# A change to a kernel

A Trainium2 kernel in Tile. Each change is traced through the code before it is run; then its result is given, and at the end why.

## The inputs

From the reference program:

~~~python
D_MODEL = 1024
BATCH = 1
SEQ = 2048
DEPTH = 1
DEC_BATCH = 1
DEC_SEQ = 32
PAST_LEN = 1024
CHUNK = 64
N_PAST_CHUNKS = 8
N_BAND = N_PAST_CHUNKS + 1
D_CONV = D_MODEL // 2
D_ATT = D_MODEL - D_CONV
HEAD_DIM = 64
N_HEADS = D_ATT // HEAD_DIM
CONV_W = 3
REL_CLIP = 128
N_REL = 2 * REL_CLIP + 1
D_PLE = 256
EPS = 1e-6
SPLITS = (D_CONV, D_CONV, D_CONV, D_CONV, D_ATT, D_ATT, D_ATT, D_ATT)
D_IN = sum(SPLITS)
kernel_name = "hybrid_conv_chunkattn_streaming_step"
_first_inputs = setup_inputs
_narrow_inputs = setup_inputs
_drawn_inputs = setup_inputs
def setup_inputs(seed: int = 0) -> dict:
    key = jax.random.key(seed)
    ks = jax.random.split(key, 20)
    kv_win = min(N_PAST_CHUNKS * CHUNK, PAST_LEN)
    f32 = jnp.float32
    nrm = lambda k, shape, s: jax.random.normal(k, shape, f32) * s
    return {
        "x_prompt": nrm(ks[0], (BATCH, SEQ, D_MODEL), 1.0),
        "x_sample": nrm(ks[1], (DEC_BATCH, DEC_SEQ, D_MODEL), 1.0),
        "cache_k": nrm(ks[2], (DEPTH, DEC_BATCH, kv_win, N_HEADS, HEAD_DIM), 1.0),
        "cache_v": nrm(ks[3], (DEPTH, DEC_BATCH, kv_win, N_HEADS, HEAD_DIM), 1.0),
        "state_conv": nrm(ks[4], (DEPTH, DEC_BATCH, CONV_W - 1, D_CONV), 1.0),
        "p_prompt": nrm(ks[5], (DEPTH, BATCH, SEQ, D_PLE), 1.0),
        "p_sample": nrm(ks[6], (DEPTH, DEC_BATCH, DEC_SEQ, D_PLE), 1.0),
        "norm_in": 1.0 + nrm(ks[7], (DEPTH, D_MODEL), 0.02),
        "w_in": nrm(ks[8], (DEPTH, D_MODEL, D_IN), D_MODEL ** -0.5),
        "conv_w": nrm(ks[9], (DEPTH, CONV_W, D_CONV), CONV_W ** -0.5),
        "rel_bias": nrm(ks[10], (DEPTH, N_HEADS, N_REL), 0.5),
        "norm_conv": 1.0 + nrm(ks[11], (DEPTH, D_CONV), 0.02),
        "norm_att": 1.0 + nrm(ks[12], (DEPTH, D_ATT), 0.02),
        "w_out": nrm(ks[13], (DEPTH, D_CONV + D_ATT, D_MODEL), (D_CONV + D_ATT) ** -0.5),
        "ple_norm": 1.0 + nrm(ks[14], (DEPTH, D_MODEL), 0.02),
        "w_ple_gate": nrm(ks[15], (DEPTH, D_MODEL, D_MODEL), D_MODEL ** -0.5),
        "w_ple_proj": nrm(ks[16], (DEPTH, D_PLE, D_MODEL), D_PLE ** -0.5),
        "final_norm": 1.0 + nrm(ks[17], (D_MODEL,), 0.02),
    }
def setup_inputs(seed=0):
    import zlib
    import numpy as np
    out = dict(_first_inputs(seed))
    spreads = {}
    factors = {}
    for name, (base, spread) in spreads.items():
        noise = np.random.default_rng([zlib.crc32(name.encode()), seed]).standard_normal(out[name].shape)
        drawn = base * np.exp(spread * noise) if base else spread * noise
        out[name] = __import__('jax').numpy.asarray(drawn.astype(out[name].dtype))
    for name, factor in factors.items():
        out[name] = (out[name] * factor).astype(out[name].dtype)
    return out
def setup_inputs(seed=0):
    out = dict(_narrow_inputs(seed))
    wider = {'norm_conv': 6.74, 'norm_att': 6.78, 'ple_norm': 12.0, 'final_norm': 3.23}
    for name, times in wider.items():
        mean = out[name].mean()
        out[name] = (mean + times * (out[name] - mean)).astype(out[name].dtype)
    return out
def setup_inputs(seed=0):
    import zlib
    import numpy as np
    out = dict(_drawn_inputs(seed))
    spreads = {}
    factors = {}
    for name, (base, spread) in spreads.items():
        noise = np.random.default_rng([zlib.crc32(name.encode()), seed]).standard_normal(out[name].shape)
        drawn = base * np.exp(spread * noise) if base else spread * noise
        out[name] = __import__('jax').numpy.asarray(drawn.astype(out[name].dtype))
    for name, factor in factors.items():
        out[name] = (out[name] * factor).astype(out[name].dtype)
    return out
~~~

## The kernel

This version passes the check below. Parts that the changes do not touch are left out, as marked.

~~~python
from contextlib import ExitStack
import concourse.bass as bass
import concourse.tile as tile
from concourse import mybir
from concourse._compat import with_exitstack
from concourse.masks import make_identity
F32 = mybir.dt.float32
F32R = mybir.dt.float32r
AF = mybir.ActivationFunctionType
ALU = mybir.AluOpType
PSUM = bass.MemoryType.PSUM
D = 1024
T = 2048
S = 32
TT = T + S
DC = 512
H = 8
HD = 64
KW = 512
DP = 256
EPS = 1e-6
CLIP = 128
BIG = 1e30
KT = 8
C0 = T
S0 = T + KW
NKEY = T + KW + S
NKT = (NKEY + 127) // 128
QPAD = T + 128
CHUNKS = [(0, 256), (256, 384), (640, 512), (1152, 512), (1664, 416)]
NCH = len(CHUNKS)
NX = TT // 128 + 1
XO = [2 * KT * o for o, _ in CHUNKS]
O_WS = [2 * KT * TT, 2 * KT * TT + 4096]
O_K1 = [0, 7360]
O_K2 = [2592, 9952]
O_Q = [5184, 12544]
O_V = 14720
O_Z = 20096
O_WO = 22176
O_PT = [O_WS[0], O_WS[0] + 1536, O_WS[1] + 4096, O_WS[1]]
GRW = O_WS[1] + 4096 + 1536
GFW = 9896
WO_AT = ([O_WO + 512 * i for i in range(21)] + [O_WS[0] + 3072 + 512 * i for i in range(2)]
         + [O_WS[1] + 1536 + 512 * i for i in range(5)])
WO_LATE = [15360, 15872, 1024, 1536]
O_Y, O_YH, O_YL, O_X1H, O_X1L, O_P = 0, 3072, 8192, 6144, 9216, 21504
_used = {o // 512 for o in WO_LATE} | {
    o // 512 + i for o in (O_Y, O_YH, O_YL, O_X1H, O_X1L) for i in range(2)}
W2_AT = ([512 * i for i in range(42) if i not in _used]
         + [O_WS[0] + 512 * i for i in range(6)]
         + [O_WS[1] + 512 * i for i in range(3)] + [O_WS[1] + 4096 + 512 * i for i in range(3)])
@with_exitstack
def hybrid_encoder_kernel(
    ctx: ExitStack, tc: tile.TileContext,
    x_prompt, x_sample, cache_k, cache_v, state_conv, p_prompt, p_sample, norm_in, w_in, conv_w,
    rel_bias, norm_conv, norm_att, w_out, ple_norm, w_ple_gate, w_ple_proj, final_norm,
    y_prompt, y_sample, k_prompt, v_prompt, conv_prompt, k_sample, v_sample, conv_sample,
):
    nc = tc.nc
    act, dve, pool, pe, sp = nc.scalar, nc.vector, nc.gpsimd, nc.tensor, nc.sync
    xp, xs = x_prompt[0], x_sample[0]
    pp, pps = p_prompt[0, 0], p_sample[0, 0]
    ck = cache_k[0, 0].rearrange("t h d -> t (h d)")
    cv = cache_v[0, 0].rearrange("t h d -> t (h d)")
# ... lines 66 to 70 left out
    ctx.enter_context(tc.manual_schedule())
    qs = tc.dram_tile((2, DC, TT), F32, name="qs")
    kd = tc.dram_tile((2, DC, NKEY), F32, name="kd")
    vd = tc.dram_tile((NKT * 128, H, 2, HD), F32, name="vd")
    zd = tc.dram_tile((DC, TT), F32, name="zd")
    yd = tc.dram_tile((2 * DC, TT), F32, name="yd")
    wd = [tc.dram_tile((18 * 128, D), F32, name=f"wd{i}") for i in range(2)]
    ext = tc.dram_tile((H, 768), F32, name="ext")
    ext2 = tc.dram_tile((H, 128, 768), F32, name="ext2")
    const = ctx.enter_context(tc.tile_pool(name="const", bufs=1))
    pspool = ctx.enter_context(tc.tile_pool(name="pspool", bufs=1, space=PSUM))
    ident = const.tile([128, 128], F32, name="ident")
    cT = const.tile([128, 44], F32, name="cT")
    mhalf = const.tile([128, 2], F32, name="mhalf")
    ones = const.tile([128, 2], F32, name="ones")
    SM = const.tile([128, 56], F32, name="SM")
    GR = const.tile([128, GRW], F32R, name="GR")
    GF = const.tile([128, GFW], F32, name="GF")
    PS = pspool.tile([128, 8, 512], F32, name="PS")
    def R(off, *shape):
        n = 1
        for s in shape:
            n *= s
        v = GR[:, off:off + n]
        return v if len(shape) == 1 else v.rearrange("p (a b) -> p a b", a=shape[0])
    def G(off, *shape):
        n = 1
        for s in shape:
            n *= s
        v = GF[:, off:off + n]
        return v if len(shape) == 1 else v.rearrange("p (a b) -> p a b", a=shape[0])
    class Ring:
        def __init__(self, items):
            self.items, self.n = items, 0
        def __call__(self):
            self.n += 1
            return self.items[(self.n - 1) % len(self.items)]
    smalls, at = {}, 0
    for nm, w, b in (("mx", 1, 6), ("sm", 1, 6), ("rs", 1, 6), ("ss", 1, 3), ("rv", 1, 3),
                     ("r", 1, 3), ("rcv", 2, 2), ("rc", 2, 2), ("s2", 1, 2), ("r2v", 1, 2),
                     ("r2", 1, 3), ("s3", 1, 2), ("r3v", 1, 2), ("r3", 1, 2)):
        smalls[nm] = Ring([SM[:, at + w * i:at + w * (i + 1)] for i in range(b)])
        at += w * b
    def small(name):
        return smalls[name]()
    def rstd(ss, n, name, rows=slice(0, 128), mean_on=None, w=1):
        t, out = small(name + "v"), small(name)
        (mean_on or pool).tensor_scalar(t[rows], ss[rows], 1.0 / n, EPS, ALU.mult, ALU.add)
        pool.tensor_tensor(out[rows], t[rows], mhalf[rows, 0:w], ALU.pow)
        return out
    Xh = [R(XO[c], KT, n) for c, (_, n) in enumerate(CHUNKS)]
    Xl = [R(XO[c] + KT * n, KT, n) for c, (_, n) in enumerate(CHUNKS)]
    WS = [(R(o, KT, 256), R(o + 2048, KT, 256)) for o in O_WS]
    RAW = G(7716, KT, 256)
    xt_r = Ring([G(i * 1024, 1024) for i in range(3)])
    junk = G(3072, 1024)
    U = G(0, T + S + 4)
    HS, SZ, T1, T2 = (G(2084 + 512 * i, 512) for i in range(4))
    hi_r = Ring([G(4132, 512), G(5156, 512)])
    lo_r = Ring([G(4644, 512), G(5668, 512)])
    KR, KO = G(6180, 512), G(6692, 4, 128)
    vhl_r = Ring([G(6180, 512), G(6692, 512)])
    za_r = Ring([G(6180, 512), G(6692, 512)])
    VR = G(4132, 256)
    LW = G(7204, 512)
    psm = Ring([0, 1, 2, 3, 4])
    pst = Ring([5, 6, 7])
    def cols(kind, i):
        return DC * "hBCzqkva".index(kind) + 128 * i
# ... lines 140 to 144 left out
    NS = len(slots)
    def load_w(s):
        if s >= NS:
            return
        (k0, i0), (k1, i1) = slots[s]
        if k0 == k1:
            c = cols(k0, i0)
            sp.dma_start(RAW, win[:, c:c + 256].rearrange("(k p) n -> p k n", p=128))
        else:
            for j, (kk, ii) in enumerate(slots[s]):
                c = cols(kk, ii)
                sp.dma_start(RAW[:, :, j * 128:(j + 1) * 128],
                             win[:, c:c + 128].rearrange("(k p) n -> p k n", p=128))
    def split_w(s, ks_=range(KT)):
        if s >= NS:
            return
        wh, wl = WS[s % 2]
        for k in ks_:
            if s == 0 and k % 2:
                dve.tensor_scalar(wh[:, k], RAW[:, k], cT[:, k:k + 1], None, ALU.mult)
            else:
                act.activation(wh[:, k], RAW[:, k], AF.Copy, scale=cT[:, k:k + 1])
            dve.scalar_tensor_tensor(wl[:, k], RAW[:, k], cT[:, k:k + 1],
                                     wh[:, k].bitcast(F32), ALU.mult, ALU.subtract)
    xts = {}
    def rows_of(i):
        return 128 if i < T // 128 else S
    def load_x(i):
        if i >= NX:
            return
        t = xt_r()
        n = rows_of(i)
        sp.dma_start(t[:n], xp[i * 128:i * 128 + n] if i < T // 128 else xs)
        xts[i] = t
    cst = G(7204, 128)[0:44]
    load_x(0)
    for r, n, src in ((0, 8, norm_in[0]), (8, 4, norm_conv[0]), (12, 4, norm_att[0]),
                      (16, 8, ple_norm[0])):
# ... lines 183 to 191 left out
    def norm_x(i):
        if i >= NX:
            return
        n = rows_of(i)
        t = xts[i]
        ss = small("ss")
        act.activation(junk[:n], t[:n], AF.Square, accum_out=ss[:n])
        r = rstd(ss, D, "r", slice(0, n))
        pool.tensor_scalar(t[:n], t[:n], r[:n], 1.0, ALU.mult, ALU.mult)
    def tr_x(i):
# ... lines 202 to 205 left out
        for h in range(2):
# ... lines 207 to 212 left out
            dve.tensor_tensor(Xl[c][:, 4 * h:4 * h + 4, o:o + n], ps[:, :, 0:n],
                              hi.bitcast(F32), ALU.subtract)
    def products(out, wh, wl, xh, xl, ks_=range(KT)):
        for k in ks_:
            pe.matmul(out, wh(k), xh(k), start=(k == ks_[0]), stop=False)
            pe.matmul(out, wh(k), xl(k), start=False, stop=False)
            pe.matmul(out, wl(k), xh(k), start=False, stop=(k == ks_[-1]))
    def block(s, j, c, bank=None):
        wh, wl = WS[s % 2]
        ps = PS[:, psm() if bank is None else bank, 0:CHUNKS[c][1]]
        js = slice(j * 128, (j + 1) * 128)
        products(ps, lambda k: wh[:, k, js], lambda k: wl[:, k, js],
                 lambda k: Xh[c][:, k, :], lambda k: Xl[c][:, k, :])
        return ps
    def split_store(ps, dst, i, spans, scale):
        n = ps.shape[-1]
        hi, lo = hi_r(), lo_r()
        act.activation(hi[:, :n].bitcast(F32R), ps, AF.Copy, scale=scale)
        dve.scalar_tensor_tensor(lo[:, :n].bitcast(F32R), ps, scale, hi[:, :n], ALU.mult,
                                 ALU.subtract)
        for b, v in enumerate((hi, lo)):
            for o, w, t0 in spans:
                sp.dma_start(dst[b, i * 128:(i + 1) * 128, t0:t0 + w], v[:, o:o + w])
# ... lines 236 to 259 left out
    def release():
        while held:
            held.pop(0)()
    def split_v(dst_r, src, rows, r0, h0):
        vhl = vhl_r().rearrange("p (h a d) -> p h a d", h=4, a=2)
        p4 = src.rearrange("p (h d) -> p h d", h=4)
        act.activation(vhl[rows, :, 0, :].bitcast(F32R), p4[rows], AF.Copy)
        dve.tensor_tensor(vhl[rows, :, 1, :].bitcast(F32R), p4[rows], vhl[rows, :, 0, :],
                          ALU.subtract)
        sp.dma_start(vd[r0:r0 + rows.stop - rows.start, h0:h0 + 4], vhl[rows])
# ... lines 270 to 272 left out
        t0, n = CHUNKS[c]
# ... lines 274 to 286 left out
    def add_weight(m, n):
# ... lines 288 to 293 left out
        def load():
            sp.dma_start(LW, src[:, n * 512:(n + 1) * 512])
        def work():
            hi, lo = hi_r(), lo_r()
            sc = 1.0 if g is None else cT[:, g:g + 1]
            act.activation(hi.bitcast(F32R), LW, AF.Copy, scale=sc)
            dve.scalar_tensor_tensor(lo.bitcast(F32R), LW, sc, hi, ALU.mult, ALU.subtract)
            for d, v in zip(wd, (hi, lo)):
                sp.dma_start(d[m * 128:(m + 1) * 128, n * 512:(n + 1) * 512], v)
        todo.append((load, work))
    def add_cache_k(m):
        def load():
            sp.dma_start(LW, ck[m * 128:(m + 1) * 128])
        def work():
            ps = PS[:, pst()]
            for c in range(4):
                pe.transpose(ps[:, c * 128:(c + 1) * 128], LW[:, c * 128:(c + 1) * 128], ident)
            hi, lo = hi_r(), lo_r()
            act.activation(hi.bitcast(F32R), ps, AF.Copy)
            dve.tensor_tensor(lo.bitcast(F32R), ps, hi, ALU.subtract)
            for b, v in enumerate((hi, lo)):
                sp.dma_start(
                    kd[b, :, C0 + m * 128:C0 + (m + 1) * 128].rearrange("(c p) t -> p c t", p=128),
                    v.rearrange("p (c t) -> p c t", c=4))
        todo.append((load, work))
    def add_cache_v(m):
        def load():
            sp.dma_start(LW, cv[m * 128:(m + 1) * 128])
        def work():
            for g in range(2):
                split_v(None, LW[:, g * 256:(g + 1) * 256], slice(0, 128), C0 + m * 128, 4 * g)
        todo.append((load, work))
    loaded = [False]
    def background():
        if loaded[0]:
            todo.pop(0)[1]()
        loaded[0] = bool(todo)
        if todo:
            todo[0][0]()
    K1, K2 = ([R(o, NKEY) for o in oo] for oo in (O_K1, O_K2))
    Q = [R(o, QPAD) for o in O_Q]
    V = R(O_V, NKT, 256)
    Z = R(O_Z, TT).bitcast(F32)
    NPT = 2
    PT = [[R(O_PT[2 * i + j], 6, 256) for j in range(2)] for i in range(NPT)]
    BIAS = {(p, h): G((4224 if p % 2 == 0 else 1024) + 640 * h, 640) for p in range(4) for h in range(2)}
    p_r = Ring([G(o, 640) for o in (5504, 6144, 6784, 2304, 2944, 3584)])
    y_r = Ring([G(0, 256), G(256, 256)])
    OWN, OFF = G(512, 256), G(768, 256)
    s_r = Ring([0, 2])
    t_r = Ring([4, 5, 6])
    def load_piece(p, r, part=None):
        if p >= 4:
            return
        t0, kn, qn = (512 * r, 512, 512) if r < 4 else (T, KW + S, S)
        if part != "z":
            for h in range(2):
                rows = slice((2 * p + h) * HD, (2 * p + h + 1) * HD)
                sp.dma_start(Q[h][:, t0:t0 + qn].bitcast(F32), qs[:, rows, t0:t0 + qn])
                for b, K in enumerate((K1[h], K2[h])):
                    sp.dma_start(K[:, t0:t0 + kn].bitcast(F32),
                                 kd[b, rows, t0:t0 + kn].unsqueeze(0).to_broadcast([2, HD, kn]))
            m0, m1 = (4 * r, 4 * r + 4) if r < 4 else (16, NKT)
            sp.dma_start(
                V[:, m0:m1, :].bitcast(F32),
                vd[m0 * 128:m1 * 128, 2 * p:2 * p + 2].rearrange("(m t) h a d -> t m (h a d)", t=128))
        if part != "kqv":
            sp.dma_start(Z[:, t0:t0 + qn], zd[p * 128:(p + 1) * 128, t0:t0 + qn])
    def load_bias(p):
        if p >= 4:
            return
        for h in range(2):
            t = BIAS[p, h]
            base = ext2[2 * p + h:2 * p + h + 1]
            sp.dma_start(t, bass.AP(tensor=base.tensor, offset=base.offset + 127,
                                    ap=[[767, 128], [1, 640]]))
    def mask_bias(p):
        if p >= 4:
            return
        for h in range(2):
            t = BIAS[p, h]
            pool.memset(t[0:64, 576:640], BIG)
            pool.memset(t[64:128, 0:64], BIG)
    def init_pt(i, j):
        for b in (1, 2):
            act.activation(PT[i][j].rearrange("p m q -> p (m q)")[:, b * 128:(b + 1) * 128],
                           ident, AF.Copy, scale=0.0)
    def init_q():
        for h in range(2):
            act.activation(Q[h][:, TT:QPAD], ident[:, 0:QPAD - TT], AF.Copy, scale=0.0)
    WO = {}
    for k in range(8):
        for b in range(2):
            for n in range(2):
                i = 4 * k + 2 * b + n
                WO[b, k, n] = R((WO_AT + WO_LATE)[i], 512)
    def load_w2(w, m, k, b, n):
        sp.dma_start(w[b, k, n].bitcast(F32),
                     wd[b][(m + k) * 128:(m + k + 1) * 128, n * 512:(n + 1) * 512])
    def load_wo(k):
        for b in range(2):
            for n in range(2):
                load_w2(WO, 0, k, b, n)
    slot_of = [0, 2, 3, 4, 5, 1]
    steps = [(p, m, h) for p in range(4) for m in range(9) for h in range(2)]
    live, pending = {}, {}
    def units(m):
        if m == 8:
            return [(0, T, T, NKEY, 0)]
        out = []
        for a in range(2):
            t = 2 * m + a
            k0 = max(0, t - 4)
            out.append((a, t * 128, k0 * 128, (t + 1) * 128, (k0 - (t - 4)) * 128))
        return out
    def emit_s(n):
        p, m, h = steps[n]
        got = []
        for a, q0, k0, k1, b0 in units(m):
            w = k1 - k0
            nb = 2 if w > 512 else 1
            hw = w // nb
            bank = s_r()
            ps = PS[:, bank:bank + 2, :]
            for kk, K in enumerate((K1[h], K2[h])):
                for b in range(nb):
                    pe.matmul(ps[:, b, 0:hw], Q[h][:, q0:q0 + 128],
                              K[:, k0 + b * hw:k0 + (b + 1) * hw], start=(kk == 0),
                              stop=(kk == 1))
            P = p_r()
            mx, sm, rs = small("mx"), small("sm"), small("rs")
            rows = slice(0, 128) if m < 8 else slice(0, S)
            pr = P[rows, b0:b0 + w]
            br = BIAS[p, h][rows, b0:b0 + w]
            got.append((P, pr, mx, sm, rs, rows, w, ps[rows, 0:nb, 0:hw], br, nb))
        live[n] = got
    def emit_max(n, a):
        if n >= len(steps) or a >= len(live[n]):
            return
        P, pr, mx, sm, rs, rows, w, ps, br, nb = live[n][a]
        dve.tensor_tensor_reduce(
            pr.rearrange("p (b c) -> p b c", b=nb), ps, br.rearrange("p (b c) -> p b c", b=nb),
            1.0, 3e38, ALU.add, ALU.min, mx[rows])
    def emit_exp(n, a):
        if n >= len(steps) or a >= len(live[n]):
            return
        P, pr, mx, sm, rs, rows, w = live[n][a][:7]
        act.activation(pr, pr, AF.Exp, bias=mx[rows], scale=-1.0, accum_out=sm[rows])
    def emit_norm(n, a):
        if n >= len(steps) or a >= len(live[n]):
            return
        P, pr, mx, sm, rs, rows, w = live[n][a][:7]
        dve.reciprocal(rs[rows], sm[rows])
        pool.tensor_scalar(pr, pr, rs[rows], 1.0, ALU.mult, ALU.mult)
        if steps[n][1] == 8:
            pool.memset(P[rows, w:640], 0.0)
    def soft(n, work=()):
        hi_lo = [w[j] for w in work for j in range(2)] + [lambda: None] * (6 - 2 * len(work))
        emit_max(n, 0)
        hi_lo[0]()
        emit_exp(n, 0)
        hi_lo[1]()
        emit_max(n, 1)
        hi_lo[2]()
        emit_exp(n, 1)
        hi_lo[3]()
        emit_norm(n, 0)
        hi_lo[4]()
        emit_norm(n, 1)
        hi_lo[5]()
    def emit_t(n):
        p, m, h = steps[n]
        got = live.pop(n)
        hi, lo = PT[n % NPT]
        p_min = max(0, 4 - 2 * m)
        na = len(got)
        nr = got[0][5].stop
        work = []
        def evac(dst_of, src):
            def f_hi():
                act.activation(dst_of(hi), src, AF.Copy)
            def f_lo():
                dve.tensor_tensor(dst_of(lo), src, dst_of(hi).bitcast(F32), ALU.subtract)
            work.append((f_hi, f_lo))
        nq = 128 * (na - 1) + nr
        for g in range(2):
            ks_ = [k for k in (1 + 2 * g, 2 + 2 * g) if k >= p_min]
            if not ks_:
                continue
            ps = PS[:, t_r()].rearrange("p (a b) -> p a b", a=2)
            for a in range(na):
                for k in ks_:
                    b = k - a
                    pe.transpose(ps[:, k - 1 - 2 * g, a * 128:a * 128 + nr],
                                 got[a][0][0:nr, b * 128:(b + 1) * 128], ident[0:nr, 0:nr])
            s0 = slot_of[ks_[0]]
            i0 = ks_[0] - 1 - 2 * g
            evac(lambda t, s0=s0, k=len(ks_): t[:, s0:s0 + k, 0:nq], ps[:, i0:i0 + len(ks_), 0:nq])
        flat = PS[:, t_r()]
        if p_min == 0:
            pe.transpose(flat[:, 0:nr], got[0][0][0:nr, 0:128], ident[0:nr, 0:nr])
        if na == 2:
            pe.transpose(flat[:, 128:256], got[1][0][:, 512:640], ident)
        v = lambda t: t.rearrange("p m (b q) -> p (m b) q", q=128)
        f = flat[:, 0:256].rearrange("p (b q) -> p b q", q=128)
        if na == 2 and p_min == 0:
            evac(lambda t: v(t)[:, 0:4:3, :], f)
        elif na == 2:
            evac(lambda t: v(t)[:, 3, :], f[:, 1])
        else:
            evac(lambda t: v(t)[:, 0, 0:nr], f[:, 0, 0:nr])
        return work
    ytiles = {}
    def emit_av(n):
        p, m, h = steps[n]
        hi, lo = PT[n % NPT]
        p_min = max(0, 4 - 2 * m)
        kts = range(p_min, 6) if m < 8 else range(0, 5)
        ps = PS[:, 7, 0:256]
        for k in kts:
            kt = 2 * m - 4 + k if m < 8 else 16 + k
            for b, t in enumerate((hi, lo)):
                pe.matmul(ps, V[:, kt, h * 128:(h + 1) * 128], t[:, slot_of[k], :],
                          start=(k == kts[0] and b == 0), stop=(k == kts[-1] and b == 1))
        w = 256 if m < 8 else S
        if h == 0:
            ytiles[p, m] = y_r()
        y = ytiles[p, m]
        a, b = OWN, OFF
        own, off = slice(64 * h, 64 * h + 64), slice(64 - 64 * h, 128 - 64 * h)
        act.activation(b[own, 0:w], ps[off, 0:w], AF.Copy)
        act.activation(a[own, 0:w], ps[own, 0:w], AF.Copy)
        pool.tensor_tensor(y[own, 0:w], a[own, 0:w], b[own, 0:w], ALU.add)
        if h == 1:
            t0 = m * 256
            pool.tensor_tensor(y[:, 0:w], y[:, 0:w], Z[:, t0:t0 + w], ALU.mult)
            sp.dma_start(yd[DC + p * 128:DC + (p + 1) * 128, t0:t0 + w], y[:, 0:w])
            if p == 0 and m < 7:
                load_wo(m)
            if m == 3:
                load_piece(p + 1, 0)
                load_bias(p + 1)
            elif m == 5:
                load_piece(p + 1, 1)
                mask_bias(p + 1)
            elif m == 8:
                for r in (2, 3, 4):
                    load_piece(p + 1, r)
    Y_RAW, YH, YL, X1H, X1L = (R(o, KT, 128) for o in (O_Y, O_YH, O_YL, O_X1H, O_X1L))
    PH, PL = R(O_P, 2, 128), R(O_P + 256, 2, 128)
    at = list(W2_AT)
    WP = {(b, k, n): R(at.pop(0), 512) for n in range(2) for k in range(2) for b in range(2)}
    WG = {(b, k, n): R(at.pop(0), 512) for n in range(2) for k in range(8) for b in range(2)}
    assert not at
    pb_r = Ring([G(7936, 256), G(8192, 256)])
    FN = G(8448, 1024)
    xb_r = Ring([G(4224, 1024), G(0, 1024)])
    x1_r = Ring([G(5248, 1024), G(1024, 1024)])
    g_r = Ring([G(6272, 1024), G(2048, 1024)])
    O = G(3072, 1024)
    SQ = G(7424, 512).rearrange("p (a b c) -> p a b c", a=2, b=2)
    ps_r = Ring(list(range(8)))
    NB = NX
    start = lambda i: i * 128 if i < NB - 1 else TT - 128
    xt, pt_, x1s, rr = {}, {}, {}, {}
    def load_y(i):
        if i < NB:
            t0 = start(i)
            sp.dma_start(Y_RAW.bitcast(F32), yd[:, t0:t0 + 128].rearrange("(k p) t -> p k t", p=128))
    def load_xp(i):
        if i >= NB:
            return
        t0 = start(i)
        n = min(T - t0, 128)
        t, q = xb_r(), pb_r()
        sp.dma_start(t[0:n], xp[t0:t0 + n])
        sp.dma_start(q[0:n], pp[t0:t0 + n])
        if n < 128:
            sp.dma_start(t[n:128], xs)
            sp.dma_start(q[n:128], pps)
        xt[i], pt_[i] = t, q
    def split_y(i):
        if i >= NB:
            return
        y = Y_RAW.bitcast(F32)
        act.activation(YH, y, AF.Copy)
        dve.tensor_tensor(YL, y, YH.bitcast(F32), ALU.subtract)
        v = y.rearrange("p (b k) t -> p b k t", b=2)
        q = (g_r.items[(i + 1) % 2] if i else FN).rearrange("p (b k t) -> p b k t", b=2, k=4)
        act.activation(q, v, AF.Square)
        pool.tensor_tensor(SQ, q[:, :, 0:2], q[:, :, 2:4], ALU.add)
        pool.tensor_tensor(SQ[:, :, 0], SQ[:, :, 0], SQ[:, :, 1], ALU.add)
    def emit_out(i, mid=None):
        if i >= NB:
            return
        pq = PS[:, ps_r(), 0:2]
        for b in range(2):
            pe.matmul(pq[:, b:b + 1], SQ[:, b, 0], ones[:, 0:1], start=True, stop=True)
        r = rstd(pq, DC, "rc", mean_on=dve, w=2)
        x = xt.pop(i)
        x1 = x1_r()
        for n in range(2):
            ns = slice(n * 512, (n + 1) * 512)
            for b in range(2):
                ps = PS[:, ps_r()]
                products(ps, lambda k: YH[:, k], lambda k: YL[:, k], lambda k: WO[0, k, n],
                         lambda k: WO[1, k, n], range(4 * b, 4 * b + 4))
                if mid and n == b == 0:
                    mid()
                dve.scalar_tensor_tensor(x1[:, ns], ps, r[:, b:b + 1],
                                         x[:, ns] if b == 0 else x1[:, ns], ALU.mult, ALU.add)
        x1s[i] = x1
    def stat_x1(i):
        if i >= NB:
            return
        ss = small("s2")
        act.activation(g_r.items[i % 2], x1s[i], AF.Square, accum_out=ss)
        rr[i] = rstd(ss, D, "r2")
    def emit_rest(i):
        x1, r2 = x1s[i], rr.pop(i)
        q = pt_.pop(i)
        def tr(src, nk, h, l):
            ps = PS[:, ps_r(), 0:nk * 128].rearrange("p (a b) -> p a b", a=nk)
            for k in range(nk):
                pe.transpose(ps[:, k], src[:, k * 128:(k + 1) * 128], ident)
            act.activation(h, ps, AF.Copy)
            dve.tensor_tensor(l, ps, h.bitcast(F32), ALU.subtract)
        tr(q, 2, PH, PL)
        for h in range(2):
            tr(x1[:, h * 512:(h + 1) * 512], 4, X1H[:, 4 * h:4 * h + 4], X1L[:, 4 * h:4 * h + 4])
        load_xp(i + 2)
        split_y(i + 2)
        load_y(i + 3)
        stat_x1(i + 1)
        def prod(n, nk, h, l, w):
            ps = PS[:, ps_r()]
            products(ps, lambda k: h[:, k], lambda k: l[:, k], lambda k: w[0, k, n],
                     lambda k: w[1, k, n], range(nk))
            return ps
        e = [prod(n, 2, PH, PL, WP) for n in range(2)]
        g = g_r.items[i % 2]
        for n in range(2):
            ns = slice(n * 512, (n + 1) * 512)
            ps = prod(n, KT, X1H, X1L, WG)
            act.activation(g[:, ns], ps, AF.Sigmoid, scale=r2)
            dve.tensor_tensor(g[:, ns], e[n], g[:, ns], ALU.mult)
            pool.tensor_tensor(x1[:, ns], x1[:, ns], g[:, ns], ALU.add)
    def final(i):
        if i < 0:
            return
        x1, g = x1s.pop(i), g_r.items[i % 2]
        ss = small("s3")
        act.activation(g, x1, AF.Square, accum_out=ss)
        r3 = rstd(ss, D, "r3")
        dve.scalar_tensor_tensor(O, x1, r3, FN, ALU.mult, ALU.mult)
        t0 = start(i)
        if i < NB - 1:
            sp.dma_start(y_prompt[0, t0:t0 + 128], O)
        else:
            sp.dma_start(y_sample[0], O[128 - S:128])
    norm_x(0)
    ps = PS[:, pst(), 0:44]
    pe.transpose(ps, cst, ident[0:44, 0:44])
    dve.tensor_copy(cT, ps)
    norm_x(1)
    split_w(0, range(4))
    tr_x(0)
    split_w(0, range(4, KT))
    load_w(1)
    load_x(3)
# ... lines 664 to 666 left out
    def x_step():
        i = nxt[0]
        if i >= NX:
            return
        norm_x(i + 1)
        tr_x(i)
        load_x(i + 2)
        nxt[0] += 1
    def keys(s, j, c):
        ps = block(s, j, c)
        i = slots[s][j][1]
        release()
        t0, n = CHUNKS[c]
        spans = [(0, n, t0)] if c < NCH - 1 else [(0, T - t0, t0), (T - t0, S, S0)]
        split_store(ps, kd, i, spans, 1.0)
        key_rows(ps, i, c)
# ... lines 683 to 701 left out
    def spread(h):
        sp.dma_start(ext2[h], ext[h].unsqueeze(0).to_broadcast([128, 768]))
# ... lines 704 to 715 left out
    for s in range(2, NS):
# ... lines 717 to 730 left out
        for c, (t0, n) in enumerate(CHUNKS):
# ... lines 732 to 754 left out
            elif kind == "B":
# ... lines 756 to 771 left out
                if c == NCH - 1:
# ... lines 773 to 778 left out
                    sp.dma_start(conv_sample[0, 0, :, cc * 128:(cc + 1) * 128], uo[:, 1])
            if s == NS - 1 and c == 2:
                load_piece(0, 0, "kqv")
                load_bias(0)
                mask_bias(0)
                init_pt(0, 0)
                init_pt(0, 1)
# ... lines 786 to 789 left out
            else:
                background()
    assert not todo
    N = len(steps)
    init_pt(1, 1)
    init_q()
    load_piece(0, 0, "z")
    for r in range(1, 5):
        load_piece(0, r)
    for n in range(1, N + 3):
        if 1 < n < N:
            emit_s(n)
        work = emit_t(n - 2) if 2 <= n < N + 2 else []
        soft(n, work)
        if n >= 3:
            emit_av(n - 3)
        if n == N - 4:
            load_y(0)
            load_xp(0)
            load_wo(7)
        if n == N:
            split_y(0)
            load_y(1)
    load_xp(1)
    sp.dma_start(FN, final_norm.unsqueeze(0).to_broadcast([128, D]))
    for w, m, nk in ((WP, 16, 2), (WG, 8, 8)):
        for n in range(2):
            for k in range(nk):
                for b in range(2):
                    load_w2(w, m, k, b, n)
    emit_out(0)
    split_y(1)
    load_y(2)
    stat_x1(0)
    for i in range(NB):
        emit_out(i + 1, mid=lambda: final(i - 1))
        emit_rest(i)
        if i == NB - 1:
            final(i - 1)
    final(NB - 1)
_INS = ["x_prompt", "x_sample", "cache_k", "cache_v", "state_conv", "p_prompt", "p_sample",
        "norm_in", "w_in", "conv_w", "rel_bias", "norm_conv", "norm_att", "w_out", "ple_norm",
        "w_ple_gate", "w_ple_proj", "final_norm"]
_OUTS = [((1, 2048, 1024), "float32"), ((1, 32, 1024), "float32"),
         ((1, 1, 512, 8, 64), "float32"), ((1, 1, 512, 8, 64), "float32"),
         ((1, 1, 2, 512), "float32"), ((1, 1, 32, 8, 64), "float32"),
         ((1, 1, 32, 8, 64), "float32"), ((1, 1, 2, 512), "float32")]
def kernel(**inputs):
    import numpy as _np
    import concourse.bacc as _bacc
    import concourse.tile as _tile
    from concourse import mybir as _mybir
    from concourse.bass_utils import run_bass_kernel_spmd as _run
    nc = _bacc.Bacc("TRN2", target_bir_lowering=False, num_devices=1)
    arrays, args = {}, []
    for name in _INS:
        a = _np.ascontiguousarray(inputs[name])
        arrays[f"in_{name}_dram"] = a
        args.append(nc.dram_tensor(f"in_{name}_dram", a.shape, _mybir.dt.from_np(a.dtype), kind="ExternalInput").ap())
    for i, (shape, dtype) in enumerate(_OUTS):
        dt = _mybir.dt.from_np(_np.dtype(dtype))
        args.append(nc.dram_tensor(f"out_{i}_dram", shape, dt, kind="ExternalOutput").ap())
# ... lines 852 to 856 left out
~~~

## The check

Each version is built for the chip and then run in the instruction-level simulator with its race detector on. The run must end, and the outputs must be finite and agree with the reference within bounds. A version can fail by a data race, a semaphore race, a deadlock, NaN or inf, wrong values, a read of memory that it has not written, or a refusal by the build. The simulator fills memory that was never written with NaN and refuses most reads of bytes that still belong to an earlier tile. Tile gives a tile its slot at its first write; tiles of one tag take their slots in the order in which the code first writes them, while other ready work may be reordered; a deadlock over slots is found when the kernel is built.

## Change 1, to the kernel above

~~~diff
--- before.py
+++ after.py
@@ -47,9 +47,14 @@
 O_Y, O_YH, O_YL, O_X1H, O_X1L, O_P = 0, 3072, 8192, 6144, 9216, 21504
 _used = {o // 512 for o in WO_LATE} | {
     o // 512 + i for o in (O_Y, O_YH, O_YL, O_X1H, O_X1L) for i in range(2)}
-W2_AT = ([512 * i for i in range(42) if i not in _used]
-         + [O_WS[0] + 512 * i for i in range(6)]
-         + [O_WS[1] + 512 * i for i in range(3)] + [O_WS[1] + 4096 + 512 * i for i in range(3)])
+_all = ([512 * i for i in range(42) if i not in _used]
+        + [O_WS[0] + 512 * i for i in range(6)]
+        + [O_WS[1] + 512 * i for i in range(3)] + [O_WS[1] + 4096 + 512 * i for i in range(3)])
+W2_STAGE = [[4096, 5632, 14848, 20480, 7680, 10240, 10752, 11264, 12800, 13312, 13824],
+            [16384, 16896, 17408, 17920]]
+W2_STAGE.append([o for o in _all if o not in W2_STAGE[0] + W2_STAGE[1]])
+W2_AT = sum(W2_STAGE, [])
+ORDER = "M0 M1 A B H0 H1 E0 L0 H2 E1 L1 R0 P0 L2 R1 P1 Y".split()
 @with_exitstack
 def hybrid_encoder_kernel(
     ctx: ExitStack, tc: tile.TileContext,
@@ -83,7 +88,7 @@
     cT = const.tile([128, 44], F32, name="cT")
     mhalf = const.tile([128, 2], F32, name="mhalf")
     ones = const.tile([128, 2], F32, name="ones")
-    SM = const.tile([128, 56], F32, name="SM")
+    SM = const.tile([128, 60], F32, name="SM")
     GR = const.tile([128, GRW], F32R, name="GR")
     GF = const.tile([128, GFW], F32, name="GF")
     PS = pspool.tile([128, 8, 512], F32, name="PS")
@@ -108,7 +113,7 @@
     smalls, at = {}, 0
     for nm, w, b in (("mx", 1, 6), ("sm", 1, 6), ("rs", 1, 6), ("ss", 1, 3), ("rv", 1, 3),
                      ("r", 1, 3), ("rcv", 2, 2), ("rc", 2, 2), ("s2", 1, 2), ("r2v", 1, 2),
-                     ("r2", 1, 3), ("s3", 1, 2), ("r3v", 1, 2), ("r3", 1, 2)):
+                     ("r2", 1, 3), ("s3", 1, 4), ("r3v", 1, 2), ("r3", 1, 2)):
         smalls[nm] = Ring([SM[:, at + w * i:at + w * (i + 1)] for i in range(b)])
         at += w * b
     def small(name):
@@ -338,7 +343,7 @@
     PT = [[R(O_PT[2 * i + j], 6, 256) for j in range(2)] for i in range(NPT)]
     BIAS = {(p, h): G((4224 if p % 2 == 0 else 1024) + 640 * h, 640) for p in range(4) for h in range(2)}
     p_r = Ring([G(o, 640) for o in (5504, 6144, 6784, 2304, 2944, 3584)])
-    y_r = Ring([G(0, 256), G(256, 256)])
+    y_r = Ring([G(0, 256), G(256, 256), G(7424, 256), G(7680, 256), G(9472, 256)])
     OWN, OFF = G(512, 256), G(768, 256)
     s_r = Ring([0, 2])
     t_r = Ring([4, 5, 6])
@@ -439,28 +444,31 @@
             return
         P, pr, mx, sm, rs, rows, w = live[n][a][:7]
         act.activation(pr, pr, AF.Exp, bias=mx[rows], scale=-1.0, accum_out=sm[rows])
+    def emit_recip(n, a):
+        if n >= len(steps) or a >= len(live[n]):
+            return
+        sm, rs, rows = live[n][a][3:6]
+        dve.reciprocal(rs[rows], sm[rows])
     def emit_norm(n, a):
         if n >= len(steps) or a >= len(live[n]):
             return
         P, pr, mx, sm, rs, rows, w = live[n][a][:7]
-        dve.reciprocal(rs[rows], sm[rows])
         pool.tensor_scalar(pr, pr, rs[rows], 1.0, ALU.mult, ALU.mult)
         if steps[n][1] == 8:
             pool.memset(P[rows, w:640], 0.0)
-    def soft(n, work=()):
-        hi_lo = [w[j] for w in work for j in range(2)] + [lambda: None] * (6 - 2 * len(work))
-        emit_max(n, 0)
-        hi_lo[0]()
-        emit_exp(n, 0)
-        hi_lo[1]()
-        emit_max(n, 1)
-        hi_lo[2]()
-        emit_exp(n, 1)
-        hi_lo[3]()
-        emit_norm(n, 0)
-        hi_lo[4]()
-        emit_norm(n, 1)
-        hi_lo[5]()
+    def soft(n, work=(), after=None):
+        ops = {"A": lambda: after and after[0](), "B": lambda: after and after[1](),
+               "Y": lambda: after and after[2]()}
+        for i in range(3):
+            for j, c in enumerate("HL"):
+                ops[f"{c}{i}"] = work[i][j] if i < len(work) else lambda: None
+        for i in range(2):
+            ops[f"M{i}"] = lambda i=i: emit_max(n, i)
+            ops[f"E{i}"] = lambda i=i: emit_exp(n, i)
+            ops[f"R{i}"] = lambda i=i: emit_recip(n, i)
+            ops[f"P{i}"] = lambda i=i: emit_norm(n, i)
+        for o in ORDER:
+            ops[o]()
     def emit_t(n):
         p, m, h = steps[n]
         got = live.pop(n)
@@ -521,136 +529,204 @@
         y = ytiles[p, m]
         a, b = OWN, OFF
         own, off = slice(64 * h, 64 * h + 64), slice(64 - 64 * h, 128 - 64 * h)
-        act.activation(b[own, 0:w], ps[off, 0:w], AF.Copy)
-        act.activation(a[own, 0:w], ps[own, 0:w], AF.Copy)
-        pool.tensor_tensor(y[own, 0:w], a[own, 0:w], b[own, 0:w], ALU.add)
-        if h == 1:
-            t0 = m * 256
-            pool.tensor_tensor(y[:, 0:w], y[:, 0:w], Z[:, t0:t0 + w], ALU.mult)
-            sp.dma_start(yd[DC + p * 128:DC + (p + 1) * 128, t0:t0 + w], y[:, 0:w])
-            if p == 0 and m < 7:
-                load_wo(m)
-            if m == 3:
-                load_piece(p + 1, 0)
-                load_bias(p + 1)
-            elif m == 5:
-                load_piece(p + 1, 1)
-                mask_bias(p + 1)
-            elif m == 8:
-                for r in (2, 3, 4):
-                    load_piece(p + 1, r)
+        def copy_off():
+            act.activation(b[own, 0:w], ps[off, 0:w], AF.Copy)
+        def copy_own():
+            act.activation(a[own, 0:w], ps[own, 0:w], AF.Copy)
+        def finish():
+            pool.tensor_tensor(y[own, 0:w], a[own, 0:w], b[own, 0:w], ALU.add)
+            if h == 1:
+                t0 = m * 256
+                pool.tensor_tensor(y[:, 0:w], y[:, 0:w], Z[:, t0:t0 + w], ALU.mult)
+                sp.dma_start(yd[DC + p * 128:DC + (p + 1) * 128, t0:t0 + w], y[:, 0:w])
+                if p == 0 and m < 7:
+                    load_wo(m)
+                if m == 3:
+                    load_piece(p + 1, 0)
+                    load_bias(p + 1)
+                elif m == 5:
+                    load_piece(p + 1, 1)
+                    mask_bias(p + 1)
+                elif m == 7:
+                    load_piece(p + 1, 2)
+                elif m == 8:
+                    load_piece(p + 1, 3)
+                if m == 1 and p > 0:
+                    load_piece(p, 4)
+        return copy_off, copy_own, finish
     Y_RAW, YH, YL, X1H, X1L = (R(o, KT, 128) for o in (O_Y, O_YH, O_YL, O_X1H, O_X1L))
+    NB = NX
+    TILES = list(range(NB - 2)) + [NB - 1, NB - 2]
+    size = lambda i: rows_of(TILES[i])
+    def parts(i, h, l):
+        return (h, l) if size(i) == 128 else (h[:, :, 0:S], h[:, :, S:2 * S])
+    def y_parts(i):
+        return (X1H, X1L) if i == 1 else parts(i, YH, YL)
+    def x_parts(i):
+        return (YH, YL) if i == NB - 1 else (X1H, X1L)
     PH, PL = R(O_P, 2, 128), R(O_P + 256, 2, 128)
     at = list(W2_AT)
-    WP = {(b, k, n): R(at.pop(0), 512) for n in range(2) for k in range(2) for b in range(2)}
-    WG = {(b, k, n): R(at.pop(0), 512) for n in range(2) for k in range(8) for b in range(2)}
+    w2_todo = []
+    WP, WG = {}, {}
+    for w, m, nk in ((WP, 16, 2), (WG, 8, 8)):
+        for n in range(2):
+            for k in range(nk):
+                for b in range(2):
+                    w[b, k, n] = R(at.pop(0), 512)
+                    w2_todo.append((w, m, k, b, n))
     assert not at
+    def load_stage(i):
+        for _ in W2_STAGE[i]:
+            load_w2(*w2_todo.pop(0))
     pb_r = Ring([G(7936, 256), G(8192, 256)])
     FN = G(8448, 1024)
     xb_r = Ring([G(4224, 1024), G(0, 1024)])
-    x1_r = Ring([G(5248, 1024), G(1024, 1024)])
+    x1_r = Ring([G(1024, 1024), G(5248, 1024)])
     g_r = Ring([G(6272, 1024), G(2048, 1024)])
     O = G(3072, 1024)
     SQ = G(7424, 512).rearrange("p (a b c) -> p a b c", a=2, b=2)
     ps_r = Ring(list(range(8)))
-    NB = NX
-    start = lambda i: i * 128 if i < NB - 1 else TT - 128
     xt, pt_, x1s, rr = {}, {}, {}, {}
     def load_y(i):
         if i < NB:
-            t0 = start(i)
-            sp.dma_start(Y_RAW.bitcast(F32), yd[:, t0:t0 + 128].rearrange("(k p) t -> p k t", p=128))
+            n, t0 = size(i), TILES[i] * 128
+            sp.dma_start(Y_RAW[:, :, 0:n].bitcast(F32),
+                         yd[:, t0:t0 + n].rearrange("(k p) t -> p k t", p=128))
     def load_xp(i):
         if i >= NB:
             return
-        t0 = start(i)
-        n = min(T - t0, 128)
-        t, q = xb_r(), pb_r()
-        sp.dma_start(t[0:n], xp[t0:t0 + n])
-        sp.dma_start(q[0:n], pp[t0:t0 + n])
-        if n < 128:
-            sp.dma_start(t[n:128], xs)
-            sp.dma_start(q[n:128], pps)
+        n, t0 = size(i), TILES[i] * 128
+        t, q = xb_r()[0:n], pb_r()[0:n]
+        sp.dma_start(t, xp[t0:t0 + n] if t0 < T else xs)
+        sp.dma_start(q, pp[t0:t0 + n] if t0 < T else pps)
         xt[i], pt_[i] = t, q
     def split_y(i):
         if i >= NB:
             return
-        y = Y_RAW.bitcast(F32)
-        act.activation(YH, y, AF.Copy)
-        dve.tensor_tensor(YL, y, YH.bitcast(F32), ALU.subtract)
+        n = size(i)
+        y = Y_RAW[:, :, 0:n].bitcast(F32)
+        yh, yl = y_parts(i)
+        act.activation(yh, y, AF.Copy)
+        dve.tensor_tensor(yl, y, yh.bitcast(F32), ALU.subtract)
         v = y.rearrange("p (b k) t -> p b k t", b=2)
-        q = (g_r.items[(i + 1) % 2] if i else FN).rearrange("p (b k t) -> p b k t", b=2, k=4)
+        q = (g_r.items[(i + 1) % 2] if i else FN).rearrange(
+            "p (b k t) -> p b k t", b=2, k=4)[:, :, :, 0:n]
+        sq = SQ[:, :, :, 0:n]
         act.activation(q, v, AF.Square)
-        pool.tensor_tensor(SQ, q[:, :, 0:2], q[:, :, 2:4], ALU.add)
-        pool.tensor_tensor(SQ[:, :, 0], SQ[:, :, 0], SQ[:, :, 1], ALU.add)
-    def emit_out(i, mid=None):
-        if i >= NB:
-            return
-        pq = PS[:, ps_r(), 0:2]
+        pool.tensor_tensor(sq, q[:, :, 0:2], q[:, :, 2:4], ALU.add)
+        pool.tensor_tensor(sq[:, :, 0], sq[:, :, 0], sq[:, :, 1], ALU.add)
+    fold_r = Ring([G(0, 512)[0:S], G(512, 512)[0:S]])
+    def token_products(i, h, l, w, n, ks_, cs=slice(0, 512)):
+        ps = PS[:, ps_r(), cs]
+        if size(i) == 128:
+            products(ps, lambda k: h[:, k], lambda k: l[:, k], lambda k: w[0, k, n][:, cs],
+                     lambda k: w[1, k, n][:, cs], ks_)
+            return ps
+        for k in ks_:
+            for b in range(2):
+                pe.matmul(ps[0:2 * S], h[:, k, 0:2 * S], w[b, k, n][:, cs],
+                          start=(k == ks_[0] and b == 0), stop=(k == ks_[-1] and b == 1))
+        t = fold_r()[:, cs]
+        act.activation(t, ps[S:2 * S], AF.Copy)
+        dve.tensor_tensor(ps[0:S], ps[0:S], t, ALU.add)
+        return ps[0:S]
+    def out_groups(i):
+        m = size(i)
+        x = xt.pop(i)
+        x1 = x1s[i] = x1_r()[0:m]
+        h, l = (X1H, X1L) if i == 1 else (YH, YL)
+        r = None
         for b in range(2):
-            pe.matmul(pq[:, b:b + 1], SQ[:, b, 0], ones[:, 0:1], start=True, stop=True)
-        r = rstd(pq, DC, "rc", mean_on=dve, w=2)
-        x = xt.pop(i)
-        x1 = x1_r()
-        for n in range(2):
-            ns = slice(n * 512, (n + 1) * 512)
-            for b in range(2):
-                ps = PS[:, ps_r()]
-                products(ps, lambda k: YH[:, k], lambda k: YL[:, k], lambda k: WO[0, k, n],
-                         lambda k: WO[1, k, n], range(4 * b, 4 * b + 4))
-                if mid and n == b == 0:
-                    mid()
-                dve.scalar_tensor_tensor(x1[:, ns], ps, r[:, b:b + 1],
+            for n in range(2):
+                ns = slice(n * 512, (n + 1) * 512)
+                ps = token_products(i, h, l, WO, n, range(4 * b, 4 * b + 4))
+                if r is None:
+                    pq = PS[0:m, ps_r(), 0:2]
+                    for a in range(2):
+                        pe.matmul(pq[:, a:a + 1], SQ[:, a, 0, 0:m], ones[:, 0:1], start=True,
+                                  stop=True)
+                    r = rstd(pq, DC, "rc", slice(0, m), mean_on=dve, w=2)
+                yield
+                dve.scalar_tensor_tensor(x1[:, ns], ps, r[0:m, b:b + 1],
                                          x[:, ns] if b == 0 else x1[:, ns], ALU.mult, ALU.add)
-        x1s[i] = x1
+    def emit_out(i, mid):
+        for j, _ in enumerate(out_groups(i)):
+            if j == (0 if i > 1 else 3):
+                mid()
     def stat_x1(i):
         if i >= NB:
             return
+        m = size(i)
         ss = small("s2")
-        act.activation(g_r.items[i % 2], x1s[i], AF.Square, accum_out=ss)
-        rr[i] = rstd(ss, D, "r2")
-    def emit_rest(i):
-        x1, r2 = x1s[i], rr.pop(i)
-        q = pt_.pop(i)
+        act.activation(g_r.items[i % 2][0:m], x1s[i], AF.Square, accum_out=ss[0:m])
+        rr[i] = rstd(ss, D, "r2", slice(0, m))
+    def emit_tr(i):
+        m = size(i)
+        q, x1 = pt_.pop(i), x1s[i]
         def tr(src, nk, h, l):
-            ps = PS[:, ps_r(), 0:nk * 128].rearrange("p (a b) -> p a b", a=nk)
+            ps = PS[:, ps_r()].rearrange("p (a b) -> p a b", a=4)[:, 0:nk, 0:m]
             for k in range(nk):
-                pe.transpose(ps[:, k], src[:, k * 128:(k + 1) * 128], ident)
+                pe.transpose(ps[:, k], src[:, k * 128:(k + 1) * 128], ident[0:m, 0:m])
+            h, l = parts(i, h, l)
             act.activation(h, ps, AF.Copy)
             dve.tensor_tensor(l, ps, h.bitcast(F32), ALU.subtract)
         tr(q, 2, PH, PL)
+        xh, xl = x_parts(i)
         for h in range(2):
-            tr(x1[:, h * 512:(h + 1) * 512], 4, X1H[:, 4 * h:4 * h + 4], X1L[:, 4 * h:4 * h + 4])
+            tr(x1[:, h * 512:(h + 1) * 512], 4, xh[:, 4 * h:4 * h + 4], xl[:, 4 * h:4 * h + 4])
+    def emit_rest(i):
+        m = size(i)
+        x1, r2 = x1s[i], rr.pop(i)
         load_xp(i + 2)
         split_y(i + 2)
         load_y(i + 3)
         stat_x1(i + 1)
-        def prod(n, nk, h, l, w):
-            ps = PS[:, ps_r()]
-            products(ps, lambda k: h[:, k], lambda k: l[:, k], lambda k: w[0, k, n],
-                     lambda k: w[1, k, n], range(nk))
-            return ps
-        e = [prod(n, 2, PH, PL, WP) for n in range(2)]
-        g = g_r.items[i % 2]
-        for n in range(2):
-            ns = slice(n * 512, (n + 1) * 512)
-            ps = prod(n, KT, X1H, X1L, WG)
-            act.activation(g[:, ns], ps, AF.Sigmoid, scale=r2)
-            dve.tensor_tensor(g[:, ns], e[n], g[:, ns], ALU.mult)
-            pool.tensor_tensor(x1[:, ns], x1[:, ns], g[:, ns], ALU.add)
+        e = [token_products(i, PH, PL, WP, n, range(2)) for n in range(2)]
+        g = g_r.items[i % 2][0:m]
+        if i == NB - 2:
+            emit_tr(i + 1)
+        elif i == NB - 1:
+            final(i - 1)
+        xh, xl = x_parts(i)
+        for n, c0, c1 in [(0, 0, 512), (1, 0, 512)] if i < NB - 1 else LAST:
+            cs, ns = slice(c0, c1), slice(n * 512 + c0, n * 512 + c1)
+            ps = token_products(i, xh, xl, WG, n, range(KT), cs)
+            act.activation(g[:, ns], ps, AF.Sigmoid, scale=r2[0:m])
+            dve.tensor_tensor(g[:, ns], e[n][:, cs], g[:, ns], ALU.mult)
+            if i < NB - 1:
+                pool.tensor_tensor(x1[:, ns], x1[:, ns], g[:, ns], ALU.add)
+            else:
+                dve.tensor_tensor(x1[:, ns], x1[:, ns], g[:, ns], ALU.add)
+                final_part(ns)
     def final(i):
         if i < 0:
             return
-        x1, g = x1s.pop(i), g_r.items[i % 2]
+        m, t0 = size(i), TILES[i] * 128
+        x1, g = x1s.pop(i), g_r.items[i % 2][0:m]
         ss = small("s3")
-        act.activation(g, x1, AF.Square, accum_out=ss)
-        r3 = rstd(ss, D, "r3")
-        dve.scalar_tensor_tensor(O, x1, r3, FN, ALU.mult, ALU.mult)
-        t0 = start(i)
-        if i < NB - 1:
-            sp.dma_start(y_prompt[0, t0:t0 + 128], O)
-        else:
-            sp.dma_start(y_sample[0], O[128 - S:128])
+        act.activation(g, x1, AF.Square, accum_out=ss[0:m])
+        r3 = rstd(ss, D, "r3", slice(0, m))
+        dve.scalar_tensor_tensor(O[0:m], x1, r3[0:m], FN[0:m], ALU.mult, ALU.mult)
+        sp.dma_start(y_prompt[0, t0:t0 + m] if t0 < T else y_sample[0], O[0:m])
+    LAST = [(0, 0, 512), (1, 0, 256), (1, 256, 512)]
+    sums = []
+    def final_part(ns):
+        x1, g = x1s[NB - 1], g_r.items[(NB - 1) % 2]
+        ss = small("s3")
+        act.activation(g[:, ns], x1[:, ns], AF.Square, accum_out=ss)
+        pool.tensor_tensor(x1[:, ns], x1[:, ns], FN[:, ns], ALU.mult)
+        sums.append(ss)
+    def final_last():
+        x1 = x1s.pop(NB - 1)
+        o = xb_r.items[(NB - 1) % 2]
+        y = y_prompt[0, TILES[-1] * 128:(TILES[-1] + 1) * 128]
+        for ss in sums[1:]:
+            dve.tensor_tensor(sums[0], sums[0], ss, ALU.add)
+        r3 = rstd(sums[0], D, "r3", mean_on=dve)
+        act.activation(o[:, 0:512], x1[:, 0:512], AF.Copy, scale=r3)
+        dve.tensor_scalar(o[:, 512:1024], x1[:, 512:1024], r3, None, ALU.mult)
+        sp.dma_start(y[:, 512:1024], o[:, 512:1024])
+        act.dma_start(y[:, 0:512], o[:, 0:512])
     norm_x(0)
     ps = PS[:, pst(), 0:44]
     pe.transpose(ps, cst, ident[0:44, 0:44])
@@ -796,37 +872,43 @@
     load_piece(0, 0, "z")
     for r in range(1, 5):
         load_piece(0, r)
-    for n in range(1, N + 3):
+    after = None
+    for n in range(1, N + 4):
         if 1 < n < N:
             emit_s(n)
         work = emit_t(n - 2) if 2 <= n < N + 2 else []
-        soft(n, work)
-        if n >= 3:
-            emit_av(n - 3)
+        soft(n, work, after)
+        after = emit_av(n - 3) if 3 <= n < N + 3 else None
         if n == N - 4:
             load_y(0)
             load_xp(0)
             load_wo(7)
-        if n == N:
+        if n == N - 3:
+            load_stage(0)
+        if n == N - 2:
             split_y(0)
             load_y(1)
+            first = out_groups(0)
+        if n >= N:
+            next(first)
+        if n == N:
+            load_stage(1)
     load_xp(1)
-    sp.dma_start(FN, final_norm.unsqueeze(0).to_broadcast([128, D]))
-    for w, m, nk in ((WP, 16, 2), (WG, 8, 8)):
-        for n in range(2):
-            for k in range(nk):
-                for b in range(2):
-                    load_w2(w, m, k, b, n)
-    emit_out(0)
     split_y(1)
     load_y(2)
+    load_stage(2)
+    sp.dma_start(FN, final_norm.unsqueeze(0).to_broadcast([128, D]))
+    for _ in first:
+        pass
     stat_x1(0)
     for i in range(NB):
-        emit_out(i + 1, mid=lambda: final(i - 1))
+        def mid():
+            final(i - 1)
+            emit_tr(i)
+        if i + 1 < NB:
+            emit_out(i + 1, mid)
         emit_rest(i)
-        if i == NB - 1:
-            final(i - 1)
-    final(NB - 1)
+    final_last()
 _INS = ["x_prompt", "x_sample", "cache_k", "cache_v", "state_conv", "p_prompt", "p_sample",
         "norm_in", "w_in", "conv_w", "rel_bias", "norm_conv", "norm_att", "w_out", "ple_norm",
         "w_ple_gate", "w_ple_proj", "final_norm"]
~~~

### Trace

1. The diff in order.
 - `W2_AT` is regrouped into `W2_STAGE` with 11, 4 and the remaining offsets of `GR`; `ORDER` is new.
 - `SM` grows to 60 columns and `s3` gets 4 slots.
 - `y_r` goes from 2 to 5 slots, adding `G(7424,256)`, `G(7680,256)`, `G(9472,256)`.
 - The reciprocal is split out of `emit_norm`; `soft` runs `ORDER` and the deferred `after` closures.
 - `emit_av` returns two copies and `finish`; pieces 2, 3 and 4 move.
 - The last phase gets `TILES`, `parts`, `token_products`, the `out_groups` generator, `emit_tr`, `final_part` and `final_last`.
 - The attention loop runs to N+3, with `load_stage(0)` at N-3, `split_y(0)` at N-2, and `next(first)` from N.

2. `SM`: 18 + 9 + 4 + 4 + 2 + 2 + 3 + 4 + 2 + 2 = 50 columns, within 60.

3. Do the early weight loads overwrite live data? N = 4·9·2 = 72. Stage 0 is issued at n=69, when `emit_s(69)` is already out and only steps 70 and 71 (m=8, keys and queries from 2048) remain. `K2[0]` starts at 2592, so its live part starts at 4640; the load at 4096 ends at 4608. 5632 is Q0 columns 448 to 960. 7680 is K1[1] columns 320 to 832. 10240 to 11776 is K2[1] columns 288 to 1824. 12800 to 14336 is Q1 up to 1792. 14848 to 15360 is V tiles 0 to 2, while `emit_av(67)` (m=6) starts at tile 8. 20480 is Z columns 384 to 896, and the products left need 1536 upward. All dead data.

4. Stage 1 at n=72: 16384 to 18432 is V tiles 6.5 to 14.5. `emit_av(69)` (m=7, tiles 10 to 15) is issued just before, and steps 70 and 71 read from tile 16, at 18816. Tile orders the overwrite after the issued reads.

5. Moved pieces. `load_piece(p+1, 2)` is issued in `finish` of step 18p+15, run in `soft(18p+19)`; its first reader in the next p is m=4, step 18(p+1)+8. Old readers of V tiles 10 and 11 (m=7) are already issued. Piece 3 is issued in `soft(18p+21)` and first needed at m=6, step 18p+30. Piece 4 is issued after m=1 and needed at m=8. These close.

6. The generator: `out_groups(0)` yields 4 times. `next(first)` runs at n=72, 73, 74, 75, and the following `for` drains it. Banks from `ps_r` are 0, then 1 for `pq`, then 2, 3, 4. Banks 0 and 1 have their last score reads in `emit_max(70, ...)` at n=70, banks 2 and 3 in `emit_max(71, ...)` at n=71. Bank 4 is taken at n=75, after the last transposes at n=73. `x1_r` gives `G(1024,1024)`, on the bias of p=3, last read at n=71; its first write is at n=73. No loss.

7. `split_y(0)` now runs at n=70. YH is 3072 to 4096, K2[0] columns 480 to 1504. YL is 8192 to 9216, K1[1] columns 832 to 1856. Both are dead. The square goes to `FN`, 8448 to 9472, clear of `G(9472,256)`. Then `pool.tensor_tensor(sq, q[:, :, 0:2], q[:, :, 2:4], ALU.add)` writes `SQ = G(7424, 512)`, columns 7424 to 7936 since `size(0)` is 128, on all 128 partitions. Does an attention output still live there?

8. `y_r()` is called once per (p, m), when h == 0, so the call index is 9p+m from 0. For p=3: m=5 has index 32, slot 2, `G(7424)`; m=6 has index 33, slot 3, `G(7680)`; m=7 has slot 4, `G(9472)`; m=8 has slot 0. Steps are 54+2m+h, so m=6 is steps 66 and 67.

9. By hand. At n=69, `after = emit_av(66)`. At n=70, `soft` runs that `finish`: y[0:64] of `G(7680)` gets head 0. Then `after = emit_av(67)`, and after it `split_y(0)` writes SQ, whose a=1 half is exactly 7680 to 7936. At n=71, `Y` runs `finish` of step 67: y[64:128] is written, then `y[:, 0:w] * Z`, then the DMA to `yd`. Partitions 0 to 63 hold sums of squares, not head 0's output. Tile orders every pair in program order, so this is no race but a clobber on every schedule.

10. The damage runs both ways. The rows of `yd` from DC+384 for tokens 1536 to 1791 are wrong for 64 channels. SQ[:, 1, 0], columns 7680 to 7808, now holds sumsq·Z on partitions 0 to 63 and y·Z, signed, on 64 to 127. Nothing rewrites it before n=72, where `pe.matmul(pq[:, a:a + 1], SQ[:, a, 0, 0:m], ones[:, 0:1], ...)` with a=1 sums it for the attention norm of tile 0.

11. Is that sum always positive? It was a sum of squares; now half its terms are signed attention values times Z. The lines that form Z are left out. With v near unit spread and some 512 keys averaged, y at tokens 1536 upward is about 0.08, so 64 signed terms times a gate near 0.5 spread by about 0.35. The positive part, from squares of small gated outputs at tokens 0 to 127, is about 0.4 to 1.5 and itself signed if Z can be negative. Over 128 tokens some sums likely fall below zero.

12. `rstd` computes the mean plus EPS and then `ALU.pow` with `mhalf`. By its use as rstd the exponent is -1/2, so a negative mean gives NaN. `r` scales `ps` into `x1[:, ns]`, so the NaN is read there, on the way to the rows of `y_prompt` for those tokens. If no sum were negative, the values would merely be wrong.

13. Remaining places. `SZ`-free parts of the last tile: `out_groups` for i=NB-1 uses YH and YL from `y_parts`, and `x_parts(NB-1)` puts x1 back into YH and YL only in `emit_tr`, after the output matmuls. The 32-token tile reads 64 stationary columns, both 32-wide halves written by `parts`; its PSUM fold reads one PSUM tensor and one SBUF tensor. `act.dma_start` is a legal HWDGE issuer.

14. Forecast: the certain fault is the overlap of `SQ` with the fourth `y_r` slot. It spoils both the stored attention output and a variance; the latter will most likely go negative for some token and surface as NaN, with finite wrong values as the alternative.

Verdict before the run: it produces NaN or inf (chance of passing: 3 in 100).

### Result

The version produced NaN or inf.

~~~text
NonfiniteError: SM_78 has 10 nan elements, 7.8125%
~~~

## Trying a fix

Steps 8 to 12 found this: the 10 NaN elements of 128 in `SM_78` fit one column of `r`, after a negative mean. The live `y` slot must move off `SQ`. Same slip, unseen there: `fold_r` overlays tile 15's `x` at `G(0, 1024)`; `G(4224, 1024)` is free.

~~~diff
--- before.py
+++ after.py
@@ -344,5 +344,5 @@
     BIAS = {(p, h): G((4224 if p % 2 == 0 else 1024) + 640 * h, 640) for p in range(4) for h in range(2)}
     p_r = Ring([G(o, 640) for o in (5504, 6144, 6784, 2304, 2944, 3584)])
-    y_r = Ring([G(0, 256), G(256, 256), G(7424, 256), G(7680, 256), G(9472, 256)])
+    y_r = Ring([G(0, 256), G(7424, 256), G(7680, 256), G(256, 256), G(9472, 256)])
     OWN, OFF = G(512, 256), G(768, 256)
     s_r = Ring([0, 2])
@@ -616,5 +616,5 @@
         pool.tensor_tensor(sq, q[:, :, 0:2], q[:, :, 2:4], ALU.add)
         pool.tensor_tensor(sq[:, :, 0], sq[:, :, 0], sq[:, :, 1], ALU.add)
-    fold_r = Ring([G(0, 512)[0:S], G(512, 512)[0:S]])
+    fold_r = Ring([G(4224, 512)[0:S], G(4736, 512)[0:S]])
     def token_products(i, h, l, w, n, ks_, cs=slice(0, 512)):
         ps = PS[:, ps_r(), cs]
~~~

For p=3, m=6, 7 and 8 now take `G(256)`, `G(9472)` and `G(0)`; m=5 in `G(7680)` is finished in `soft(69)`, before `split_y(0)`. No column is added. Folds for position 15 run either before `load_xp(16)` fills `G(4224, 1024)` or after `emit_out(16)` has consumed it, and `final_last` writes there later. The remaining risk is another fault in the rewritten last phase, such as a refused operand or a wrong value in the 32-token tile. Chance of passing: 87 in 100.

The patched version passed the check.

The pass confirms both patched lines together; no run tested either alone, so the `fold_r` fault rests on the printed columns, and the patched version was not run on a chip. The patch cures: the addresses change, and no wait or barrier is written. It gives up nothing of the change: five `y` slots, the early `split_y(0)` and the fold all stay. The try's "tile 15's `x`" is position i=15; `TILES[15]` is 16, the 32-token tile. No further place shows.

## Why change 1 failed

The rule comes from the code: one address range may not hold two live values. Tile keeps the writes in program order, so a chip would compute the same clobbered data (not run).

Before the change both `y` slots lay in columns 0 to 512, each `finish` was part of `emit_av`, and `split_y(0)` came at n=N. Nothing of `y` could meet `SQ`.

The fold falls under the same rule. The change itself brought it in: scratch for a product may not lie on an input that the same group still has to read. For i=15 the copy into `fold_r` comes before `x[:, ns]` is read, which would spoil `y_sample` with finite values.

The trace in hindsight. The forecast was right. Steps 8 to 10 decided it and hold: slot 3, the order at n=70 and n=71, and the sum at n=72 all recount. Step 11's sizes (0.08, 0.35, 0.4 to 1.5) are guesses, since the lines forming `Z` are left out, and step 12 infers the exponent from use. Step 13 closed the fold by its operand memories alone and never checked its columns: `xb_r` gives i=15 slot 1, `G(0, 1024)`, and `fold_r` lay in `G(0, 512)` and `G(512, 512)`. The patched version has neither fault.

To carry over. When a change delays the last write of a hand-placed ring slot and starts the next phase earlier, compute the ring index of each output still open and compare its columns with every next-phase buffer. Do the same for new scratch slices against the inputs still to be read.
